# A change to a kernel

A Trainium2 kernel in raw Bass. Each change is traced through the code before it is run; then its result is given, and at the end why.

## The inputs

From the reference program:

~~~python
D_MODEL = 1024
BATCH = 1
SEQ = 1024
DEPTH = 2
DEC_BATCH = 8
DEC_SEQ = 1
PAST_LEN = 1024
PAGE_SIZE = 128
N_MIXERS = 2
N_CONV_LAYERS = (DEPTH + 1) // 2
N_ATTN_LAYERS = DEPTH // 2
CONV_WIDTH = 31
N_HEADS = 16
N_KV_HEADS = 4
HEAD_DIM = D_MODEL // N_HEADS
GROUP = N_HEADS // N_KV_HEADS
ROT_DIM = HEAD_DIM // 4
ROPE_THETA = 500000.0
WINDOW = 128
BLOCK = 128
D_FF = 11 * D_MODEL // 4
FFN_CONV_WIDTH = 3
EPS = 1e-6
kernel_name = "hybrid_conformer_conv_swa_sink_convffn_step"
_drawn_inputs = setup_inputs
def setup_inputs(seed: int = 0) -> dict:
    key = jax.random.key(seed)
    ks = jax.random.split(key, 26)
    def nrm(k, shape, scale=1.0):
        return jax.random.normal(k, shape, jnp.float32) * scale
    buf = min(WINDOW, PAST_LEN)
    qkv_w = (N_HEADS + 2 * N_KV_HEADS) * HEAD_DIM
    return {
        "x_prompt": nrm(ks[0], (BATCH, SEQ, D_MODEL)),
        "x_sample": nrm(ks[1], (DEC_BATCH, DEC_SEQ, D_MODEL)),
        "state_conv": nrm(ks[2], (N_CONV_LAYERS, DEC_BATCH, CONV_WIDTH - 1, D_MODEL), 0.5),
        "cache_k": nrm(ks[3], (N_ATTN_LAYERS, DEC_BATCH, buf, N_KV_HEADS, HEAD_DIM)),
        "cache_v": nrm(ks[4], (N_ATTN_LAYERS, DEC_BATCH, buf, N_KV_HEADS, HEAD_DIM)),
        "state_ffn": nrm(ks[5], (DEPTH, DEC_BATCH, FFN_CONV_WIDTH - 1, D_FF)),
        "norm_mix": 1.0 + nrm(ks[6], (DEPTH, D_MODEL), 0.01),
        "norm_ffn": 1.0 + nrm(ks[7], (DEPTH, D_MODEL), 0.01),
        "norm_final": 1.0 + nrm(ks[8], (D_MODEL,), 0.01),
        "conv_w_pw1": nrm(ks[9], (N_CONV_LAYERS, D_MODEL, 2 * D_MODEL), D_MODEL ** -0.5),
        "conv_b_pw1": nrm(ks[10], (N_CONV_LAYERS, 2 * D_MODEL), 0.01),
        "conv_w_dw": nrm(ks[11], (N_CONV_LAYERS, CONV_WIDTH, D_MODEL), CONV_WIDTH ** -0.5),
        "conv_b_dw": nrm(ks[12], (N_CONV_LAYERS, D_MODEL), 0.01),
        "conv_ln_g": 1.0 + nrm(ks[13], (N_CONV_LAYERS, D_MODEL), 0.01),
        "conv_ln_b": nrm(ks[14], (N_CONV_LAYERS, D_MODEL), 0.01),
        "conv_w_pw2": nrm(ks[15], (N_CONV_LAYERS, D_MODEL, D_MODEL), D_MODEL ** -0.5),
        "conv_b_pw2": nrm(ks[16], (N_CONV_LAYERS, D_MODEL), 0.01),
        "attn_w_qkv": nrm(ks[17], (N_ATTN_LAYERS, D_MODEL, qkv_w), D_MODEL ** -0.5),
        "attn_sinks": nrm(ks[18], (N_ATTN_LAYERS, N_HEADS), 0.5),
        "attn_w_o": nrm(ks[19], (N_ATTN_LAYERS, N_HEADS * HEAD_DIM, D_MODEL), (N_HEADS * HEAD_DIM) ** -0.5),
        "ffn_w_in": nrm(ks[20], (DEPTH, D_MODEL, 2 * D_FF), D_MODEL ** -0.5),
        "ffn_w_dw": nrm(ks[21], (DEPTH, FFN_CONV_WIDTH, D_FF), FFN_CONV_WIDTH ** -0.5),
        "ffn_b_dw": nrm(ks[22], (DEPTH, D_FF), 0.01),
        "ffn_w_down": nrm(ks[23], (DEPTH, D_FF, D_MODEL), D_FF ** -0.5),
    }
def setup_inputs(seed=0):
    import zlib
    import numpy as np
    out = dict(_drawn_inputs(seed))
    spreads = {}
    factors = {'norm_mix': 4.711,
     'norm_ffn': 5.08,
     'norm_final': 34.863,
     'conv_b_pw1': 5.357,
     'conv_b_dw': 4.128,
     'conv_ln_g': 7.02,
     'conv_ln_b': 8.0,
     'conv_b_pw2': 4.699,
     'attn_sinks': 64.0,
     'ffn_b_dw': 8.0}
    for name, (base, spread) in spreads.items():
        noise = np.random.default_rng([zlib.crc32(name.encode()), seed]).standard_normal(out[name].shape)
        drawn = base * np.exp(spread * noise) if base else spread * noise
        out[name] = __import__('jax').numpy.asarray(drawn.astype(out[name].dtype))
    for name, factor in factors.items():
        out[name] = (out[name] * factor).astype(out[name].dtype)
    return out
~~~

## The kernel

This version passes the check below. Parts that the changes do not touch are left out, as marked.

~~~python
from contextlib import ExitStack, contextmanager
import numpy as np
import concourse.bass as bass
from concourse import mybir
F32 = mybir.dt.float32
F32R = mybir.dt.float32r
ALU = mybir.AluOpType
ACT = mybir.ActivationFunctionType
AX = mybir.AxisListType.X
P = 128
D = 1024
KT = D // P
# ... lines 13 to 17 left out
BANK = 512
NB = SEQ // P
F = 2816
FT = F // P
# ... lines 22 to 32 left out
HT = T // 2
QC = HT // 2
KP = KT // 2
ND = 2
NU = 7
FA = FT - ND
UA = NU * FA
MGROUPS = [(4 * g, min(4 * g + 4, FT)) for g in range((FT + 3) // 4)]
UB = KT * len(MGROUPS)
UL = UA + UB
MM_BEFORE = [28, 100]
# ... lines 44 to 108 left out
def build(nc, a):
    ctx = ExitStack()
    with ctx:
# ... lines 112 to 122 left out
        MD = nc.dram_tensor("mid_spill", (FT, P, T), F32, kind="Internal").ap()
        with ExitStack() as s:
            WF = sb("WF", [P, 2, 2, D], F32, s)
        W = sb("W", [P, 2, 2, D], F32R)
        RAW = sb("RAW", [P, 2, D])
        CST = sb("CST", [P, NCONST])
        PAR = sb("PAR", [P, NPAR, KT])
        FPAR = sb("FPAR", [P, 2 * NFR, FT])
# ... lines 131 to 147 left out
        GKEEP = sb("GKEEP", [P, 2, FT, 2 + NS])
# ... lines 149 to 203 left out
        S2W, RAWX = WK[:, 2, HT:HT + BANK], WK[:, 3, 0:BANK]
# ... lines 205 to 215 left out
        def z_slot(f):
            return 0 if (f - ND) % 2 == 0 else 3
        V_SLOT, Y_SLOT = 1, 2
        def unit(part, n, t=W):
            return t[:, n % 4 // 2, part, n % 2 * BANK:(n % 2 + 1) * BANK]
        def quad(l, f, i):
            if i < 3:
                return i, 32 * (l * (FA + UB // 4) + f - ND + 1)
            if (f - ND) % 2 == 0:
                return 3, 32 * (l * (FA // 2 + UB // 4) + (f - ND) // 2 + 1)
            return 4, 32 * (l * (FA // 2) + (f - ND) // 2 + 1)
        def down_quad(l, u):
            q = (0, 2, 1, 3)[u % 4]
            before = FA if q < 3 else FA // 2
            return q, 32 * ((l + 1) * before + l * (UB // 4) + u // 4 + 1)
        def raw_quad(q):
            return RAWX if q == 4 else RAW[:, q // 2, q % 2 * BANK:(q % 2 + 1) * BANK]
# ... lines 233 to 273 left out
        s_mm = sem("dense_done")
# ... lines 275 to 322 left out
        s_q = [sem(f"raw_quarter_loaded{q}") for q in range(5)]
        s_us = sem("weight_sum_ready")
        s_uh = sem("weight_unit_hi")
        s_ul = sem("weight_unit_ready")
        s_ud = sem("product_done")
# ... lines 328 to 393 left out
        HEADS, KV_READY, KV_ROWS = 2 + 2 * KT, 5, 2
        ROW_DMAS, HIST_DMAS, TAP_DMAS = 8, 2, 5
        XBANKS = (1, 4, 2, 5, 6, 7, 1, 4, 2, 5, 6, 7, 2, 5, 6, 7)
        GAINS, TAPS = R_DW * KT, (NPAR - R_DW) * KT
        FROWS = ACC2[:, 0:7 * P].rearrange("p (t n) -> p t n", t=7)
        ROWS = WK[:, 0, 0:4 * P].rearrange("p (t n) -> p t n", t=4)
        XUNITS = [(half, m) for half in range(2) for m in range(KT)]
        def X_PS(u):
            return PS[:, XBANKS[u], :]
        def x_half(t, u):
            half, m = XUNITS[u]
            return t[:, m, half * BANK:(half + 1) * BANK]
        STORES = 13
        s_late_dmas = [0]
        block = ctx.enter_context(nc.Block())
        @block.sync
        def _(sp):
            ready = Count()
            n = [0]
            def load(src_halves, slot):
                if n[0] >= 2:
                    sp.wait_ge(s_w, ready.at(1))
                n[0] += 1
                for h, src in enumerate(src_halves):
                    dst = RAW[h * HD:(h + 1) * HD, slot, :]
                    dst = dst.rearrange("p (k n) -> p k n", k=src.shape[-2])
                    sp.dma_start(dst, src).then_inc(s_raw[slot], 16)
                ready.n += 1
            def halves(w, col):
                return [w[h * HD:(h + 1) * HD, :, bass.ds(col, P)] for h in range(2)]
            w_quads = [a["ffn_w_in"][l].rearrange("(j o p) n -> o p j n", o=2, p=P) for l in range(2)]
            def quarter(signal, q, src):
                for h in range(2):
                    dst = raw_quad(q)[h * HD:(h + 1) * HD, 0:src.shape[1] * P].rearrange("p (k n) -> p k n", k=src.shape[1])
                    sp.dma_start(dst, src[h * HD:(h + 1) * HD]).then_inc(signal, 16)
            def in_quarter(l, f, i):
                q, _ = quad(l, f, i)
                col = f * P + (F if i >= 2 else 0)
                quarter(s_q[q], q, w_quads[l][i % 2, :, :, col:col + P])
            def down_quarter(l, u):
                lo, hi = MGROUPS[u // KT]
                q, _ = down_quad(l, u)
                if u == 0 or u == 1:
                    sp.wait_ge(s_us, 4 * FA * (l + 1) - 1)
                elif u == 2:
                    sp.wait_ge(s_us, 4 * FA * (l + 1))
                elif u == 3:
                    sp.wait_ge(s_ul, l * UL + UA - NU)
                else:
                    sp.wait_ge(s_ul, l * UL + UA + u - 3)
                m = u % KT
                quarter(s_q[q], q, w_dn[l][:, lo:hi, m * P:(m + 1) * P])
            def store_mid(l, f):
                sp.wait_ge(s_m, l * FT + f + 1)
                sp.dma_start(MD[f], MM).then_inc(s_md, 16)
            def load_mid(l, g):
                if g == 0:
                    sp.wait_ge(s_ud, l * UA + UA - NU + 3)
                elif g < 3:
                    sp.wait_ge(s_ud, (l + 1) * UA)
                else:
                    sp.wait_ge(s_mm, MM_BEFORE[l] + KT * (g - 2 if g < 5 else g - 1))
                lo, hi = MGROUPS[g]
                sp.wait_ge(s_md, 16 * (l * FT + hi))
                for t in range(hi - lo):
                    done = l * len([1 for b, e in MGROUPS if e - b > t]) + g
                    if done:
                        sp.wait_ge(s_ml[t], 16 * done)
                    sp.dma_start(MFR[mid_group(g)][:, t, 1, :], MD[lo + t]).then_inc(s_ml[t], 16)
            def gate_rows_out(l):
                sp.wait_ge(s_gkt, 3 * (l + 1))
                sp.dma_start(a["new_ffn_prompt"][l, 0], GROWS[0:2, 0:F]).then_inc(s_gks, 16)
                sp.dma_start(a["new_ffn_sample"][l, :, 1, :], GROWS[2:2 + NS, 0:F]).then_inc(s_gks, 16)
            MM = WK[:, 6, 0:T]
            def ffn(l):
                for f in range(ND):
                    load(halves(w_in[l], f * P), 0)
                    load(halves(w_in[l], f * P + F), 1)
                sp.wait_ge(s_w, ready.at(1))
                in_quarter(l, ND, 0)
                in_quarter(l, ND, 1)
                store_mid(l, 0)
                sp.wait_ge(s_w, ready.at())
                in_quarter(l, ND, 2)
                in_quarter(l, ND, 3)
                sp.wait_ge(s_sum, 2 if l == 0 else 4)
                in_quarter(l, ND + 1, 3)
                store_mid(l, 1)
                for f in range(ND, FT - 1):
                    n = l * FA + f - ND
                    sp.wait_ge(s_us, 4 * n + 3)
                    in_quarter(l, f + 1, 0)
                    in_quarter(l, f + 1, 2)
                    sp.wait_ge(s_us, 4 * n + 4)
                    in_quarter(l, f + 1, 1)
                    if f + 2 < FT:
                        sp.wait_ge(s_ul, l * UL + NU * (f - ND + 1))
                        in_quarter(l, f + 2, 3)
                    store_mid(l, f)
                for u in range(4):
                    down_quarter(l, u)
                load_mid(l, 0)
                store_mid(l, FT - 1)
                for g in range(len(MGROUPS)):
                    if g + 1 < len(MGROUPS):
                        load_mid(l, g + 1)
                    if g == 2:
                        gate_rows_out(l)
                        if l == 0:
                            sp.dma_start(WK[:, 7:9, 0:T], a["const_rope"].rearrange("p (a n) -> p a n", a=2)).then_inc(s_tab, 16)
                    for m in range(KT):
                        u = g * KT + m + 4
                        if u < UB:
                            down_quarter(l, u)
                sp.wait_ge(s_ul, (l + 1) * UL)
            def relay_in(i):
                sp.wait_ge(s_gs, i + 1)
                for g in range(NGR):
                    if i > 0:
                        sp.wait_ge(s_td, NGR * (i - 1) + g + 1)
                    for r in range(NPH):
                        dst = PB[r * PCH:(r + 1) * PCH, :, g, PAD:PAD + SPP].bitcast(F32)
                        src = GS[g * PCH:(g + 1) * PCH, :, (NPH - 1 - r) * SPP:(NPH - r) * SPP].bitcast(F32)
                        sp.dma_start(dst, src).then_inc(s_in[g], 16)
            def last_rows_out():
                for g in range(NGR):
                    sp.wait_ge(s_ev, NGR * (KT - 1) + g + 1)
                    for r in range(NPH // 2):
                        sp.dma_start(conv_rows(KT - 1, g, r), CP[r * PCH:(r + 1) * PCH, g, :]).then_inc(s_out, 16)
            def prompt(half, first, last):
                for b in range(first, last):
                    sp.dma_start(XIN[:, b, :], a["x_prompt"][0, b * P:(b + 1) * P, :]).then_inc(s_x[half], 16)
            def stacked(base, src, signal):
                done, count = 0, src.shape[0]
                while done < count:
                    row = base + done
                    n = min(count - done, P - row % P)
                    sp.dma_start(FROWS[row % P:row % P + n, row // P, :], src[done:done + n]).then_inc(signal, 16)
                    done += n
# ... lines 533 to 548 left out
            for l in range(2):
                b = l * NFR
                stacked((b + FR_W) * FT, a["ffn_w_dw"][l].rearrange("k (f p) -> (k f) p", p=P), s_late)
                stacked((b + FR_B) * FT, a["ffn_b_dw"][l:l + 1].rearrange("k (f p) -> (k f) p", p=P), s_late)
                stacked((b + FR_ST) * FT, a["state_ffn"][l].rearrange("b k (f p) -> (b k f) p", p=P), s_late)
# ... lines 554 to 613 left out
                    sp.wait_ge(s_ya, n_ // 2 + 1)
                sp.dma_start(a["y_prompt"][0, n_ * P:(n_ + 1) * P, :], YOUT[:, n_, :]).then_inc(s_st, 16)
            sp.wait_ge(s_trr, yr.next())
            sp.dma_start(a["y_sample"][:, 0, :], WK[0:NS, 7, 0:D]).then_inc(s_st, 16)
            sp.wait_ge(s_cks, 16 * 2)
            sp.wait_ge(s_gks, 16 * 4)
            sp.wait_ge(s_st, 16 * STORES)
        @block.gpsimd
        def _(pool):
            started, ready, hi = Count(), Count(), Count()
            raw = [Count(), Count()]
            def split(slot, per, free):
                pool.wait_ge(s_raw[slot], raw[slot].next(per))
                if free:
                    pool.wait_ge(s_wstart, started.at())
                started.n += 1
                halve(slot)
            def halve(slot):
                pool.sem_inc(s_go, 1)
                nc.gpsimd.tensor_copy(W[:, slot, 0, :], RAW[:, slot, :]).then_inc(s_hi, hi.up())
                pool.wait_ge(s_hi, hi.at())
                nc.gpsimd.tensor_tensor(W[:, slot, 1, :], RAW[:, slot, :],
                                                  W[:, slot, 0, :].bitcast(F32), ALU.subtract).then_inc(s_w, ready.up())
            def stretch(count, per=32):
                with turns(pool, 0, count // 2, {started: 2, ready: 2, hi: 2, raw[0]: per, raw[1]: per}):
                    split(0, per, True)
                    split(1, per, True)
            def ffn_units(l):
                split(0, 32, True)
                split(1, 32, True)
                split(0, 32, True)
                split(1, 32, True)
                for f in range(ND, FT):
                    if f == ND:
                        units_head(l, f)
                    units_tail(l, f)
                    if f + 1 < FT:
                        units_head(l, f + 1)
                for u in range(UB):
                    down_unit(l, u)
            def minus_hi(l, f, i, src):
# ... lines 655 to 690 stand in the diff
                q, landed = down_quad(l, u)
                pool.wait_ge(s_q[q], landed)
                if u < 4:
                    pool.wait_ge(s_ud, (l + 1) * UA + u - 3)
                else:
                    pool.wait_ge(s_mm, MM_BEFORE[l] + u - 3)
                nc.gpsimd.tensor_copy(unit(0, u)[:, 0:n], raw_quad(q)[:, 0:n]).then_inc(s_uh, 1)
                pool.wait_ge(s_uh, l * UL + UA + u + 1)
                nc.gpsimd.tensor_tensor(unit(1, u)[:, 0:n], raw_quad(q)[:, 0:n], unit(0, u)[:, 0:n].bitcast(F32),
                                        ALU.subtract).then_inc(s_ul, 1)
            def after_units(l):
                pool.wait_ge(s_mm, MM_BEFORE[l] + UB - 2)
                split(0, 32, True)
                pool.wait_ge(s_mm, MM_BEFORE[l] + UB)
                split(1, 32, True)
            nc.gpsimd.memset(COEF[:, :, :], 0.0).then_inc(s_cz, 1)
            split(0, 32, False)
            split(1, 32, True)
            def add_conv(i):
                pool.wait_ge(s_d, i + 1)
                if i == 0:
                    nc.gpsimd.tensor_copy(ACC, CONV[:, 0, :]).then_inc(s_cs, 1)
                    pool.wait_ge(s_sqc, 1)
                    nc.gpsimd.tensor_copy(ACC2[:, :], SQC).then_inc(s_cs, 1)
                    return
                pool.wait_ge(s_cs, 2 * i)
                nc.gpsimd.tensor_tensor(ACC, ACC, CONV[:, i, :], ALU.add).then_inc(s_cs, 1)
                pool.wait_ge(s_sqc, i + 1)
                nc.gpsimd.tensor_tensor(ACC2[:, :], ACC2[:, :], SQC, ALU.add).then_inc(s_cs, 1)
            split(0, 32, True)
            split(1, 32, True)
            for i in range(2, KT):
                split(0, 32, True)
                split(1, 32, True)
                if i == 3:
                    add_conv(0)
                if i >= 3:
                    add_conv(i - 2)
            split(0, 32, True)
            pool.wait_ge(s_raw[1], raw[1].next(32))
            pool.wait_ge(s_td, NGR * (KT - 2) + 1)
# ... lines 732 to 747 left out
        def attention_dve(dve, finish_last_tile, heads_lo):
# ... lines 749 to 756 left out
            def keys_lo(p):
                dve.wait_ge(s_kvh, kvh.next(2 if p == 0 else 1))
                v.tensor_tensor(KR[:, 1, p, P:PADK], WK[:, K_TILE[p], 0:T], KR[:, 0, p, P:PADK].bitcast(F32),
                                        ALU.subtract).then_inc(s_kv, own.up())
# ... lines 761 to 764 left out
            def values_lo():
                v.memset(VR[:, :, 0, :].bitcast(F32), 0.0).then_inc(s_kv, own.up())
                dve.wait_ge(s_kvh, kvh.next(2))
                v.tensor_tensor(VR[:, 1, 1:NB + 1, :].rearrange("p (a b) n -> p a (b n)", b=2), PS[:, 4:8, :],
                                        VR[:, 0, 1:NB + 1, :].rearrange("p (a b) n -> p a (b n)", b=2).bitcast(F32),
                                        ALU.subtract).then_inc(s_kv, own.up())
# ... lines 771 to 774 left out
            def q_lo(n, p):
                dve.wait_ge(s_qh, qh.next())
                v.tensor_tensor(QS[:, p, 1, :].rearrange("p (g n) -> p g n", g=GROUP),
                                       QA[:, p, :, n * P:(n + 1) * P],
                                       QS[:, p, 0, :].rearrange("p (g n) -> p g n", g=GROUP).bitcast(F32), ALU.subtract).then_inc(s_qs, qs.up())
            def stats(n, p, b):
# ... lines 781 to 788 left out
                v.tensor_tensor(by_half(SMALL[:, b, 2, :]), by_half(SMALL[:, b, 1, :]), nsink, ALU.subtract).then_inc(s_nm, nm.up())
            def norm(n, p, b):
                dve.wait_ge(s_ex, ex.next())
                v.tensor_tensor(SMALL[:, b, 5, :], SMALL[:, b, 3, :], SMALL[:, b, 4, :], ALU.add).then_inc(s_small, small.up())
                dve.wait_ge(s_small, small.at())
                v.reciprocal(SMALL[:, b, 6, :], SMALL[:, b, 5, :]).then_inc(s_pd, pn.up())
            def probs_lo():
                dve.wait_ge(s_pth, pth.next())
                v.tensor_tensor(PT[:, 1], PS[:, 4:6, :], PT[:, 0].bitcast(F32), ALU.subtract).then_inc(s_ptl, ptl.up())
# ... lines 798 to 853 left out
            v.tensor_tensor(sn, sn, neg, ALU.add).then_inc(s_small, small.up())
            dve.wait_ge(s_small, small.at())
            v.tensor_tensor(sw, sw, wide(neg), ALU.add).then_inc(s_svx, svx.up())
            dve.wait_ge(s_sa, sa.next())
            v.tensor_reduce(den, sbw, mybir.AxisListType.XY, ALU.add).then_inc(s_small, small.up())
            dve.wait_ge(s_small, small.at())
            v.tensor_tensor(den, den, es, ALU.add).then_inc(s_small, small.up())
            dve.wait_ge(s_small, small.at())
            v.tensor_tensor(den, den, sn, ALU.add).then_inc(s_small, small.up())
# ... lines 863 to 890 left out
        def _(dve):
# ... lines 892 to 896 left out
            sums, root, rec, bc, bcr = (Count() for _ in range(5))
# ... lines 898 to 900 left out
            def split_lo(m, x, gain=None):
                dve.wait_ge(s_hh, hh.next())
                if gain is None:
                    v.tensor_tensor(htile(1, m), x, htile(0, m).bitcast(F32), ALU.subtract).then_inc(s_h, h.up())
                else:
                    v.scalar_tensor_tensor(htile(1, m), x, gain, htile(0, m).bitcast(F32),
                                                 ALU.mult, ALU.subtract).then_inc(s_h, h.up())
            def add_square(o):
                dve.wait_ge(s_sq, sq.next())
                dve.wait_ge(s_acc, acc.at())
                v.tensor_tensor(ACC, ACC, SQ[o], ALU.add).then_inc(s_acc, acc.up())
            def clear_acc():
                if sums.due():
                    dve.wait_ge(s_sum, sums.at())
# ... lines 915 to 918 left out
            def norm_scale():
                sums.n += 1
# ... lines 921 to 928 left out
            def x_add(m, s, bias=None):
                dve.wait_ge(s_mm, mm.next())
                x = chunks(tile(X, m))
                if bias is None:
                    v.tensor_tensor(x, side(s), x, ALU.add).then_inc(s_pr, pr.up())
                else:
                    v.scalar_tensor_tensor(x, side(s), bias, x, ALU.add, ALU.add).then_inc(s_pr, pr.up())
# ... lines 936 to 969 left out
            def first_samples():
# ... lines 971 to 975 left out
                v.tensor_tensor(H[:, 1, :, SEQ:T], xs, H[:, 0, :, SEQ:T].bitcast(F32), ALU.subtract).then_inc(s_xs, 1)
            for u, (half, m) in enumerate(XUNITS):
                dve.wait_ge(s_hh, hh.next())
                lo = v.scalar_tensor_tensor(x_half(H[:, 1], u), X_PS(u), par(m, R_MIX), x_half(H[:, 0], u).bitcast(F32),
                                            ALU.mult, ALU.subtract)
# ... lines 981 to 987 left out
            def first_square(m):
                dve.wait_ge(s_sq, m + 1)
                if acc.due():
                    dve.wait_ge(s_acc, acc.at())
                    v.tensor_tensor(ACC, ACC, SQ[m % 2], ALU.add).then_inc(s_acc, acc.up())
                else:
                    v.tensor_tensor(ACC, SQ[0], SQ[1], ALU.add).then_inc(s_acc, acc.up())
# ... lines 995 to 1015 left out
            def conv_samples(i):
# ... lines 1017 to 1023 left out
                v.tensor_reduce(TM[:, 240:248], TM[:, 0:240].rearrange("p (b k) -> p b k", b=NS), AX, ALU.add).then_inc(s_v, own.up())
                dve.wait_ge(s_v, own.at())
                v.scalar_tensor_tensor(TM[:, 248:256], GL[:, SEQ:T], par(i, R_DW + HIST), TM[:, 240:248],
                                            ALU.mult, ALU.add).then_inc(s_v, own.up())
                dve.wait_ge(s_v, own.at())
                v.tensor_scalar(by_phase(CONV[:, i, :])[:, :, SPP:TPP], phases(TM[:, 248:256]), par(i, R_BDW), None,
                                ALU.add).then_inc(s_smp, 1)
            def shift_tile(i):
                dve.wait_ge(s_out, 16 * NGR * NPH * (i + 1))
                dve.wait_ge(s_smp, i + 1)
                v.tensor_tensor(CONV[:, i, :], CONV[:, i, :], M0, ALU.subtract).then_inc(s_d, 1)
# ... lines 1035 to 1040 left out
            def ffn_parameters():
# ... lines 1042 to 1044 left out
                v.tensor_copy(flat[:, 4 * P:2 * NFR * FT], PS[:, 7, 0:2 * NFR * FT - 4 * P]).then_inc(s_trr, trr.up())
            def glu_lo(i):
# ... lines 1047 to 1050 left out
                v.tensor_tensor(GS[:, 1, 0:SEQ].rearrange("p (r n) -> p r n", r=NPH), phases(GL[:, 0:SEQ]),
                                GS[:, 0, 0:SEQ].rearrange("p (r n) -> p r n", r=NPH).bitcast(F32), ALU.subtract).then_inc(s_gs, 1)
            def lag_tables():
# ... lines 1054 to 1058 left out
                v.tensor_tensor(COEFL[:, :, :].rearrange("p a b -> p (a b)"), table, rounded.bitcast(F32),
                                ALU.subtract).then_inc(s_v, own.up())
# ... lines 1061 to 1068 left out
            for i in range(KT):
                dve.wait_ge(s_mm, mm.next())
# ... lines 1071 to 1080 left out
                else:
# ... lines 1082 to 1084 left out
                    dve.wait_ge(s_mm, mm.next())
# ... lines 1086 to 1090 left out
                v.scalar_tensor_tensor(GL, TA, par(i, R_B1), SIG, ALU.add, ALU.mult).then_inc(s_glu, 1)
# ... lines 1092 to 1126 left out
            v.scalar_tensor_tensor(TOK[:, 0, 0:NB], PS[:, 4, 0:NB], 1.0 / D, TOK[:, 0, 0:NB], ALU.mult, ALU.subtract)
            v.scalar_tensor_tensor(TOK[0:NS, 0, NB:NB + 1], PS[0:NS, 4, NB:NB + 1], 1.0 / D, TOK[0:NS, 0, NB:NB + 1],
                                   ALU.mult, ALU.subtract).then_inc(s_var, 1)
            dve.wait_ge(s_mu, 1)
            def centred(m):
                v.tensor_tensor(CONV[:, m, :], CONV[:, m, :], MU, ALU.subtract).then_inc(s_cg, 1)
# ... lines 1133 to 1143 left out
            for m in range(KT):
# ... lines 1145 to 1149 left out
                v.tensor_tensor(H[:, 1, m, :], LNOUT[m % 3], H[:, 0, m, :].bitcast(F32), ALU.subtract).then_inc(s_h, h.up())
# ... lines 1151 to 1157 left out
            def ffn(l):
                base = l * NFR
                def gate(s, f):
                    dve.wait_ge(s_mm, mm.next())
# ... lines 1162 to 1166 left out
                    v.scalar_tensor_tensor(t, GB[:, 1:1 + SEQ], fpar(f, base + FR_W + 1), t, ALU.mult, ALU.add).then_inc(s_v, own.up())
                    dve.wait_ge(s_v, own.at())
                    v.scalar_tensor_tensor(t, GB[:, 0:SEQ], fpar(f, base + FR_W), t, ALU.mult, ALU.add).then_inc(s_v, own.up())
                    sample_taps(f)
                def sample_taps(f):
# ... lines 1172 to 1174 left out
                    v.scalar_tensor_tensor(t, st[:, 1, :], fpar(f, base + FR_W + 1), t, ALU.mult, ALU.add).then_inc(s_v, own.up())
                    dve.wait_ge(s_v, own.at())
                    v.scalar_tensor_tensor(t, st[:, 0, :], fpar(f, base + FR_W), t, ALU.mult, ALU.add).then_inc(s_gc, gc.up())
                def value(s):
                    dve.wait_ge(s_silu, silu.next())
                    dve.wait_ge(s_mm, mm.next())
# ... lines 1181 to 1186 left out
                def operand_sums(j):
                    e, o = 2 * j, 2 * j + 1
                    first, second = slice(0, HT), slice(HT, T)
                    ge, go = par(e, R_FFN + l), par(o, R_FFN + l)
                    v.tensor_tensor(T1F[:, j, :], X[:, e, second], X[:, e, first], ALU.subtract).then_inc(s_ts, ts.up())
                    dve.wait_ge(s_ta, ta.next())
                    v.scalar_tensor_tensor(T3F[:, j, :], X[:, o, second], go, T2F[:, j, :], ALU.mult, ALU.subtract).then_inc(s_ts, ts.up())
                    dve.wait_ge(s_ts, ts.at())
                    v.scalar_tensor_tensor(T2F[:, j, :], X[:, e, first], ge, T3F[:, j, :], ALU.mult, ALU.add).then_inc(s_ts, ts.up())
                    dve.wait_ge(s_th, th.next())
                    v.scalar_tensor_tensor(T1L[:, j, :], T1F[:, j, :], ge, T1H[:, j, :].bitcast(F32), ALU.mult, ALU.subtract).then_inc(s_tl, 1)
                    dve.wait_ge(s_th, th.next())
                    v.tensor_tensor(T3L[:, j, :], T3F[:, j, :], T3H[:, j, :].bitcast(F32), ALU.subtract).then_inc(s_tl, 1)
                    dve.wait_ge(s_th, th.next())
                    v.tensor_tensor(T2L[:, j, :], T2F[:, j, :], T2H[:, j, :].bitcast(F32), ALU.subtract).then_inc(s_tl, 1)
                def last_operand_sum(j):
                    e, o = 2 * j, 2 * j + 1
                    if j == 0:
                        dve.wait_ge(s_mm, MM_BEFORE[l])
                    out = HF[:, 1, e, HT:T]
                    dve.wait_ge(s_tl, 16 * l + 3 * j + 3)
                    v.tensor_tensor(out, T2H[:, j, :].bitcast(F32), T2L[:, j, :].bitcast(F32), ALU.add).then_inc(s_v, own.up())
                    dve.wait_ge(s_v, own.at())
                    v.scalar_tensor_tensor(out, X[:, o, 0:HT], par(o, R_FFN + l), out, ALU.mult, ALU.subtract).then_inc(s_ts, ts.up())
                def last_operand_lo(j):
                    e = 2 * j
                    dve.wait_ge(s_th, th.next())
                    v.tensor_tensor(H[:, 1, e, HT:T], HF[:, 1, e, HT:T], H[:, 0, e, HT:T].bitcast(F32), ALU.subtract).then_inc(s_tl, 1)
                def taps(f, lo, hi):
                    t = TT[:, lo:hi]
                    dve.wait_ge(s_t2, t2.next())
                    v.scalar_tensor_tensor(t, GB[:, 1 + lo:1 + hi], fpar(f, base + FR_W + 1), t, ALU.mult, ALU.add).then_inc(s_v, own.up())
                    dve.wait_ge(s_v, own.at())
                    return v.scalar_tensor_tensor(t, GB[:, lo:hi], fpar(f, base + FR_W), t, ALU.mult, ALU.add)
                def first_half(f):
                    n, done = l * FA + f - ND, l * UA + NU * (f - ND)
                    y = product(Y_SLOT)
                    dve.wait_ge(s_ud, done + 4)
                    dve.wait_ge(s_p1, n + 1)
                    v.tensor_tensor(y, y, pair_of(S1P), ALU.add).then_inc(s_v, own.up())
                    dve.wait_ge(s_t2, t2.at())
                    dve.wait_ge(s_v, own.at())
# ... lines 1229 to 1239 stand in the diff
                    v.tensor_tensor(vv, vv, pair_of(U2P), ALU.add).then_inc(s_v, own.up())
                    dve.wait_ge(s_v, own.at())
                    v.tensor_tensor(pair_of(GB[:, 2 + HT:2 + T]), vv, pair_of(RS[:, HT:T]), ALU.mult).then_inc(s_gf, 1)
                    dve.wait_ge(s_gf, 2 * n + 2)
                    taps(f, HT, SEQ).then_inc(s_v, own.up())
                    sample_taps(f)
                def values(f):
                    n, done = l * FA + f - ND, l * UA + NU * (f - ND)
                    z, y = product(z_slot(f)), product(Y_SLOT)
                    dve.wait_ge(s_silu, silu.next())
                    dve.wait_ge(s_ud, done + 7)
                    v.tensor_tensor(z, z, pair_of(TT[:, 0:HT]), ALU.mult).then_inc(s_v, own.up())
                    dve.wait_ge(s_v, own.at())
                    dve.wait_ge(s_md, 16 * m_.at())
                    v.tensor_tensor(pair_of(MM[:, 0:HT]), z, pair_of(RS[:, 0:HT]), ALU.mult).then_inc(s_zr, 1)
                    dve.wait_ge(s_silu, silu.next())
                    dve.wait_ge(s_c22, n + 1)
# ... lines 1257 to 1262 stand in the diff
                    v.tensor_tensor(MGR[b][:, t, 1, :], MFR[b][:, t, 1, :], MGR[b][:, t, 0, :].bitcast(F32), ALU.subtract).then_inc(s_mid, 1)
                sums.n += 1
                operand_sums(0)
                token_scale()
                operand_sums(1)
                token_broadcast()
                if l == 0:
                    dve.wait_ge(s_cks, 16 * 2)
                v.memset(GB[:, 0:2], 0.0).then_inc(s_v, own.up())
                dve.wait_ge(s_v, own.at())
                gate(0, 0)
                operand_sums(2)
# ... lines 1275 to 1287 stand in the diff
                        mid_lo(0, 1)
                    values(f)
                mid_lo(0, 2)
                mid_lo(0, 3)
                for g in range(len(MGROUPS) - 1):
                    lo, hi = MGROUPS[g + 1]
                    for m in range(KT):
                        x_add(m, m % 2)
                        if m % 2 == 1 and m // 2 < hi - lo:
                            mid_lo(g + 1, m // 2)
                residual(lambda o: o, None, True, R_MIX + 1 if l == 0 else None)
            ffn(0)
            heads, swapped = Count(), Count()
            v.memset(SW, 0.0).then_inc(s_sz, 1)
            norm_scale()
            dve.wait_ge(s_gks, 16 * 2)
            for j in range(2):
                dve.wait_ge(s_mm, mm.next())
                v.tensor_tensor(chunks(WK[:, 4 + j, 0:T]), side(j), chunks(RS), ALU.mult).then_inc(s_pr, pr.up())
            dve.wait_ge(s_tab, 16)
            v.tensor_tensor(COS, COS, RS, ALU.mult).then_inc(s_v, own.up())
            dve.wait_ge(s_v, own.at())
            v.tensor_tensor(SIN, SIN, RS, ALU.mult).then_inc(s_v, own.up())
            dve.wait_ge(s_v, own.at())
            def raw_heads(t):
                s = t % 2
                dve.wait_ge(s_mm, mm.next())
                if heads.due():
                    dve.wait_ge(s_heads, heads.at())
                v.tensor_copy(chunks(WK[:, 1 + t % 2, 0:T]), side(s)).then_inc(s_pr, pr.up())
            def turn_heads(t):
                if heads.due():
                    dve.wait_ge(s_heads, heads.at())
                dve.wait_ge(s_pr, pr.at())
                v.tensor_tensor(WK[:, 3, 0:T], WK[:, 1 + t % 2, 0:T], COS, ALU.mult).then_inc(s_v, own.up())
            def turned_heads(t):
                R = WK[:, 1 + t % 2, 0:T]
                T1 = WK[:, 3, 0:T]
                dve.wait_ge(s_swap, swapped.next(16 * 4))
                dve.wait_ge(s_v, own.at())
                v.tensor_tensor(R, SW, SIN, ALU.mult).then_inc(s_v, own.up())
                dve.wait_ge(s_v, own.at())
                if t < 2:
                    v.tensor_tensor(WK[:, K_TILE[t], 0:T], T1, R, ALU.add).then_inc(s_heads, heads.up())
# ... lines 1332 to 1335 left out
                for o in range(2):
                    src = slice(o * HD, (o + 1) * HD)
                    v.tensor_tensor(QA[rows, j // 2, 2 * (q % 2) + o, :], T1[src, :], R[src, :], ALU.add).then_inc(s_heads, heads.up())
# ... lines 1339 to 1344 left out
            def heads_lo(m, cols):
                dve.wait_ge(s_hh, hh.next())
                v.tensor_tensor(H[:, 1, m, cols], qt[:, m, cols], H[:, 0, m, cols].bitcast(F32), ALU.subtract).then_inc(s_h, h.up())
# ... lines 1348 to 1360 left out
        def _(act):
# ... lines 1362 to 1373 left out
            hh, h, sums, root = Count(), Count(), Count(), Count()
# ... lines 1375 to 1379 left out
            def roots():
                act.wait_ge(s_sum, sums.next())
# ... lines 1382 to 1384 left out
            def residual(row, gain=None, freed=None):
# ... lines 1386 to 1403 left out
                if freed is not None:
                    act.wait_ge(s_hf, freed)
                    first_sides(0, FIRST)
                    act.wait_ge(s_mm, pr.n + 1)
# ... lines 1408 to 1447 left out
            for s, half in ((0, WK[:, 3, 0:T]), (1, WK[:, 2, 0:T])):
                act.wait_ge(s_mm, s + 1)
# ... lines 1450 to 1527 left out
            def ffn(l):
# ... lines 1529 to 1548 left out
                def unit_hi(f, i):
                    n = NU * (f - ND) + i
                    if i in (0, 3, 6):
                        q, landed = quad(l, f, {0: 0, 3: 1, 6: 3}[i])
                        act.wait_ge(s_q[q], landed)
                        src = raw_quad(q)
                        if n < 2:
                            act.wait_ge(s_mm, MM_BEFORE[l] - 1)
                        elif n < 4:
                            act.wait_ge(s_mm, MM_BEFORE[l])
                        else:
                            act.wait_ge(s_ud, l * UA + n - 3)
                    else:
                        act.wait_ge(s_us, 4 * (l * FA + f - ND) + {1: 1, 2: 2, 4: 3, 5: 4}[i])
                        src = S2W if i == 2 else unit(1, n, WF)
                        if i == 2:
                            if n < 4:
                                act.wait_ge(s_mm, MM_BEFORE[l])
                            else:
                                act.wait_ge(s_ud, l * UA + n - 3)
                    F_(unit(0, n), src, ACT.Copy).then_inc(s_uh, 1)
                def gate_half(f, lo, hi):
                    act.wait_ge(s_gf, 2 * l * FA + gt.next())
# ... lines 1572 to 1578 left out
                def copied(f, i, dst, slot, signal):
                    act.wait_ge(s_ud, l * UA + NU * (f - ND) + i + 1)
# ... lines 1581 to 1596 left out
                unit_hi(ND, 0)
                unit_hi(ND, 1)
                for j in range(KP):
                    last_operand_hi(j)
                unit_hi(ND, 2)
                for f in range(ND, FT):
# ... lines 1603 to 1609 left out
                    if f + 1 < FT:
# ... lines 1611 to 1613 left out
                    if f + 1 < FT:
# ... lines 1615 to 1636 left out
            def take_gate_rows(l, part):
                act.wait_ge(s_gk, 3 * l + part + 1)
                if part == 0:
                    act.wait_ge(s_md, 16 * FT * (l + 1))
# ... lines 1641 to 1663 left out
            act.wait_ge(s_mm, pr.n + 4 + KT)
# ... lines 1665 to 1720 left out
            act.wait_ge(s_rec, sums.n + 1)
# ... lines 1722 to 1838 left out
        def _(pe):
# ... lines 1840 to 1844 left out
            sums, rec, bc, bcr = (Count() for _ in range(4))
# ... lines 1846 to 1852 left out
            def dense(side, slot, wait_h=False, hooks={}, free=False):
# ... lines 1854 to 1869 left out
                last.then_inc(s_mm, mm.up())
            def dense_pair():
# ... lines 1872 to 1874 left out
                for k in range(KT):
                    pe.wait_ge(s_h, h.next())
                    for slot in range(2):
# ... lines 1878 to 1884 left out
                        if k == KT - 1:
                            last.then_inc(s_mm, mm.up())
            def products(l, f):
                n, first = l * FA + f - ND, f == ND
                u0, done0 = l * UL + NU * (f - ND), l * UA + NU * (f - ND)
                z = z_slot(f)
                def run(i, slot, operand, opened, closed):
                    pe.wait_ge(s_ul, u0 + i + 1)
                    w0 = NU * (f - ND) + i
                    for j in range(KP):
                        if first and i in FRESH:
                            pe.wait_ge(s_tl, 16 * l + FRESH[i](j))
                        for q, (wp, hp) in enumerate(PASSES):
                            for c in range(2):
                                last = matmul(PS[:, 2 * slot + c, 0:QC], unit(wp, w0)[:, j * P:(j + 1) * P],
# ... lines 1900 to 1902 left out
                    last.then_inc(s_ud, 1)
# ... lines 1904 to 1906 left out
                elif f == ND + 1:
# ... lines 1908 to 1918 left out
                if not first:
                    pe.wait_ge(s_m, l * FT + f)
# ... lines 1921 to 1927 left out
            def down(l, g, m):
                lo, hi = MGROUPS[g]
                u, side, b = g * KT + m, m % 2, mid_group(g)
                pe.wait_ge(s_ul, l * UL + UA + u + 1)
                if u == 0:
                    assert mm.n == MM_BEFORE[l]
                    pe.wait_ge(s_gf, 2 * (l + 1) * FA)
                    pe.wait_ge(s_zr, (l + 1) * FA - 1)
                if u == 1:
                    pe.wait_ge(s_m, (l + 1) * FT)
                begin_group()
                for t in range(hi - lo):
                    if m == 0:
                        pe.wait_ge(s_mid, l * FT + lo + t + 1)
                    for q, (wp, hp) in enumerate(PASSES):
                        for c in range(NCH):
                            last = matmul(PS[:, 3 * side + c, 0:CH], unit(wp, u)[:, t * P:(t + 1) * P],
                                          MGR[b][:, t, hp, c * CH:(c + 1) * CH],
                                          start=(t == 0 and q == 0), stop=(t == hi - lo - 1 and q == 2))
                last.then_inc(s_mm, mm.up())
            def token_sums():
# ... lines 1949 to 1953 left out
                last.then_inc(s_sum, sums.up())
# ... lines 1955 to 1972 left out
            def turn_unit(u):
# ... lines 1974 to 1976 left out
                before = [o for o in range(u) if XBANKS[o] == XBANKS[u]]
                if before:
                    old = before[-1]
# ... lines 1980 to 2013 left out
            def ffn_rows():
                pe.wait_ge(s_late, 16 * s_late_dmas[0])
                pe.wait_ge(s_coef, 2)
                for t in range(7):
                    n = min(P, 2 * NFR * FT - t * P)
# ... lines 2019 to 2060 left out
            last.then_inc(s_mm, mm.up())
# ... lines 2062 to 2066 left out
            last.then_inc(s_mm, mm.up())
# ... lines 2068 to 2138 left out
            def gate_rows(l, part):
                if part > 0:
                    pe.wait_ge(s_gkt, 3 * l + part)
                for j, f in enumerate(range(8 * part, min(8 * part + 8, FT))):
                    last = transpose(PS[0:2 + NS, 6 + j // 4, (j % 4) * P:(j % 4 + 1) * P], GKEEP[:, l, f, :])
                last.then_inc(s_gk, 1)
            def ffn(l):
# ... lines 2146 to 2149 left out
                for f in range(ND, FT):
# ... lines 2151 to 2182 left out
            for slot in range(2):
# ... lines 2184 to 2187 left out
                last.then_inc(s_mm, mm.up())
# ... lines 2189 to 2195 left out
            for b in range(NB):
                if b == 3:
                    pe.wait_ge(s_root, sums.n + 1)
# ... lines 2199 to 2231 left out
~~~

## The check

Each version is built for the chip and then run in the instruction-level simulator with its race detector on. The run must end, and the outputs must be finite and agree with the reference within bounds. A version can fail by a data race, a semaphore race, a deadlock, NaN or inf, wrong values, a read of memory that it has not written, or a refusal by the build. The simulator fills memory that was never written with NaN and refuses most reads of bytes that still belong to an earlier tile.

## Change 1, to the kernel above

~~~diff
--- before.py
+++ after.py
@@ -655,36 +655,18 @@
                 n = NU * (f - ND) + i
                 pool.wait_ge(s_uh, l * UL + n + 1)
                 nc.gpsimd.tensor_tensor(unit(1, n), src, unit(0, n).bitcast(F32), ALU.subtract).then_inc(s_ul, 1)
-            def raw_of(l, f, i):
-                q, landed = quad(l, f, i)
-                pool.wait_ge(s_q[q], landed)
-                return raw_quad(q)
             def units_head(l, f):
-                n, sums = NU * (f - ND), 4 * (l * FA + f - ND)
-                a11, a21, a22 = raw_of(l, f, 0), raw_of(l, f, 2), raw_of(l, f, 3)
-                minus_hi(l, f, 0, a11)
-                if f == ND:
-                    pool.wait_ge(s_mm, MM_BEFORE[l] - 1)
-                else:
-                    pool.wait_ge(s_ud, l * UA + n + 1 - 3)
-                nc.gpsimd.tensor_tensor(unit(1, n + 1, WF), a21, a22, ALU.add).then_inc(s_us, 1)
-                pool.wait_ge(s_us, sums + 1)
-                pool.wait_ge(s_ul, l * UL + n)
-                nc.gpsimd.tensor_tensor(S2W, unit(1, n + 1, WF), a11, ALU.subtract).then_inc(s_us, 1)
+                n = NU * (f - ND)
+                minus_hi(l, f, 0, raw_quad(quad(l, f, 0)[0]))
+                pool.wait_ge(s_us, 4 * (l * FA + f - ND) + 2)
                 minus_hi(l, f, 1, unit(1, n + 1, WF))
-                pool.wait_ge(s_us, sums + 2)
                 minus_hi(l, f, 2, S2W)
             def units_tail(l, f):
-                n, sums = NU * (f - ND), 4 * (l * FA + f - ND)
-                a11, a12, a21, a22 = (raw_of(l, f, i) for i in range(4))
-                minus_hi(l, f, 3, a12)
-                pool.wait_ge(s_ud, l * UA + n + 4 - 3)
-                nc.gpsimd.tensor_tensor(unit(1, n + 4, WF), a11, a21, ALU.subtract).then_inc(s_us, 1)
+                n = NU * (f - ND)
+                minus_hi(l, f, 3, raw_quad(quad(l, f, 1)[0]))
                 minus_hi(l, f, 4, unit(1, n + 4, WF))
-                pool.wait_ge(s_ud, l * UA + n + 5 - 3)
-                nc.gpsimd.tensor_tensor(unit(1, n + 5, WF), a12, S2W, ALU.subtract).then_inc(s_us, 1)
                 minus_hi(l, f, 5, unit(1, n + 5, WF))
-                minus_hi(l, f, 6, a22)
+                minus_hi(l, f, 6, raw_quad(quad(l, f, 3)[0]))
             def down_unit(l, u):
                 lo, hi = MGROUPS[u // KT]
                 n = (hi - lo) * P
@@ -1229,11 +1211,13 @@
                     v.tensor_tensor(pair_of(GB[:, 2:2 + HT]), y, pair_of(RS[:, 0:HT]), ALU.mult).then_inc(s_gf, 1)
                     dve.wait_ge(s_gf, 2 * n + 1)
                     taps(f, 0, HT).then_inc(s_gc, gc.up())
-                def second_half(f):
+                def upper_half(f):
                     n, done = l * FA + f - ND, l * UA + NU * (f - ND)
                     dve.wait_ge(s_ud, done + 5)
                     dve.wait_ge(s_p5, n + 1)
                     v.tensor_tensor(product(Y_SLOT), product(z_slot(f)), pair_of(S5P), ALU.add).then_inc(s_c22, 1)
+                def second_half(f):
+                    n, done = l * FA + f - ND, l * UA + NU * (f - ND)
                     dve.wait_ge(s_ud, done + 6)
                     dve.wait_ge(s_p6, n + 1)
                     vv = product(V_SLOT)
@@ -1257,6 +1241,30 @@
                     v.tensor_tensor(y, y, pair_of(TT[:, HT:T]), ALU.mult).then_inc(s_v, own.up())
                     dve.wait_ge(s_v, own.at())
                     v.tensor_tensor(pair_of(MM[:, HT:T]), y, pair_of(RS[:, HT:T]), ALU.mult).then_inc(s_m, m_.up())
+                def raw_of(f, i):
+                    q, landed = quad(l, f, i)
+                    dve.wait_ge(s_q[q], landed)
+                    return raw_quad(q)
+                def first_weight_sums(f):
+                    n, before = NU * (f - ND), 4 * (l * FA + f - ND)
+                    a11, a21, a22 = raw_of(f, 0), raw_of(f, 2), raw_of(f, 3)
+                    if f == ND:
+                        dve.wait_ge(s_mm, MM_BEFORE[l] - 1)
+                    else:
+                        dve.wait_ge(s_ud, l * UA + n + 1 - 3)
+                    v.tensor_tensor(unit(1, n + 1, WF), a21, a22, ALU.add).then_inc(s_us, 1)
+                    dve.wait_ge(s_us, before + 1)
+                    if f > ND:
+                        dve.wait_ge(s_ul, l * UL + n - NU + 3)
+                    v.tensor_tensor(S2W, unit(1, n + 1, WF), a11, ALU.subtract).then_inc(s_us, 1)
+                def last_weight_sums(f):
+                    n, before = NU * (f - ND), 4 * (l * FA + f - ND)
+                    a11, a12, a21 = (raw_of(f, i) for i in range(3))
+                    dve.wait_ge(s_ud, l * UA + n + 4 - 3)
+                    v.tensor_tensor(unit(1, n + 4, WF), a11, a21, ALU.subtract).then_inc(s_us, 1)
+                    dve.wait_ge(s_ud, l * UA + n + 5 - 3)
+                    dve.wait_ge(s_us, before + 2)
+                    v.tensor_tensor(unit(1, n + 5, WF), a12, S2W, ALU.subtract).then_inc(s_us, 1)
                 def mid_lo(g, t):
                     dve.wait_ge(s_mh, mh.next())
                     b = mid_group(g)
@@ -1275,13 +1283,18 @@
                 value(1)
                 operand_sums(3)
                 gate(0, 1)
+                first_weight_sums(ND)
                 value(1)
                 for j in range(KP):
                     last_operand_sum(j)
                 for j in range(KP):
                     last_operand_lo(j)
                 for f in range(ND, FT):
+                    last_weight_sums(f)
                     first_half(f)
+                    upper_half(f)
+                    if f + 1 < FT:
+                        first_weight_sums(f + 1)
                     second_half(f)
                     if f == FT - 1:
                         mid_lo(0, 0)
~~~

### Trace

1. The diff in order.
 - Pool `raw_of` goes, and with it Pool's waits on `s_q`.
 - Pool `units_head`: the two sums into `unit(1, n + 1, WF)` and `S2W` go, with their `s_mm`/`s_ud`/`s_ul` waits. One wait on `s_us` at sums+2 now stands before `minus_hi` 1.
 - Pool `units_tail`: the sums into units n+4 and n+5 go, with their `s_ud` waits. `minus_hi` 3 and 6 read `raw_quad` directly.
 - DVE `second_half` is split into `upper_half` (products 5, `s_c22`) and the rest.
 - DVE gains `raw_of`, `first_weight_sums` and `last_weight_sums`, which increment `s_us`.
 - DVE order: `first_weight_sums(ND)` before the last `value(1)`. Per f: `last_weight_sums(f)`, `first_half`, `upper_half`, `first_weight_sums(f+1)`, `second_half`, `values`.

2. Does Pool still read landed raw data? `minus_hi` starts with `pool.wait_ge(s_uh, l * UL + n + 1)`. For i = 0, 3, 6 that increment comes from `unit_hi`, which does `act.wait_ge(s_q[q], landed)` on the same quad. The landing is therefore inherited through Act for each raw quarter that Pool still reads. Closed.

3. Do the in-place units survive? `unit(1, n, WF)` is the F32 name for the lo part that `minus_hi` overwrites. Sum 2 reads unit n+1 on DVE, and Pool overwrites it in `minus_hi` 1 only after `s_us` ≥ sums+2, so the read is over. Units n+4 and n+5 are overwritten after `s_uh` n+5 and n+6, whose `unit_hi` waited for `s_us` +3 and +4. Closed by those waits.

4. Are the sum destinations free? Unit n+1 shares its slot with n-3; `s_ud` ≥ n-2 says product n-3 is done. Unit n+4 shares with n and waits for `s_ud` n+1; unit n+5 shares with n+1 and waits for n+2. Product n+1 itself needed `s_ul` n+2, so `minus_hi` 1 and its source are past. S2W for f+1 waits for `s_ul` at l·UL + (n+7) - 7 + 3 = n+3, which is `minus_hi` 2 of f, the last reader on Pool. Sum 4 of f, the other reader, is earlier on the DVE queue than sum 1 of f+1, and `dve.wait_ge(s_us, before + 1)` on that sum's increment, right before sum 2 of f+1, covers it. Sum 4 waits for `s_us` before+2, so S2W is written. Closed.

5. Do the first trip's waits hold? l = 0: `first_weight_sums(2)` waits for `s_mm` ≥ 27, which precedes `value(1)` at 28. Its quarters come from `in_quarter(l, ND, 0)`, `2` and `3`. SP first passes `store_mid(l, 0)`, needing `s_m` 1, given by the earlier `value(1)`, then `s_w`. None depends on the later DVE call. No cycle.

6. Does the steady trip hang? In trip f, DVE waits in `first_weight_sums(f+1)` for quads 0 and 2, which SP loads after `s_us` 4n+3. `last_weight_sums(f)` is earlier in the same trip. SP must pass `store_mid(l, f-1)`, needing `values(f-1)`, also earlier. Quad 3/4 of f+1 was asked for in SP's trip f-1, after `s_ul` for that f. `s_ud` n+5 equals what `upper_half` already waited for. No cycle.

7. Who releases the raw quarters? SP frees them by `s_us`:
   `sp.wait_ge(s_us, 4 * n + 3)` then `in_quarter(l, f + 1, 0)` and `2`;
   `sp.wait_ge(s_us, 4 * n + 4)` then `in_quarter(l, f + 1, 1)`.
   Before the change these increments came from Pool, behind its own raw reads in program order. Now they come from DVE, so each Pool and Act reader needs its own path.

8. Quad 0 (a11): readers are `unit_hi` 0, `minus_hi` 0, sum 2 and sum 3. Sum 3 waits for `s_ud` n+1. Product 0 waits `pe.wait_ge(s_ul, u0 + i + 1)` = n+1, which is `minus_hi` 0 done, itself after `unit_hi` 0. Closed. Quad 2 (a21): only sums 1 and 3, both DVE. Closed. Quads 3/4 (a22): `in_quarter(l, f + 2, 3)` waits for `s_ul` NU·(f-ND+1), all seven `minus_hi` of f. Closed.

9. Quad 1 (a12): readers are sum 4, `unit_hi(f, 3)` on Act and `minus_hi(f, 3, raw_quad(quad(l, f, 1)[0]))` on Pool. Sum 4 waits for `s_ud` n+1, `s_ud` n+2 and `s_us` before+2. Take f = 2, l = 0, n = 0: `s_us` 4 needs `s_ud` ≥ 2. Product 1 needs `s_ul` ≥ 2. `minus_hi` 3 is the increment that makes `s_ul` 4. Nothing in `s_us` = 4 asks for `s_ul` 4 or for `s_uh` 4.

10. Could another wait give the order? DVE's earlier work is the dense part for f = 2, or trip f-1 after that. `values(f-1)` asks for products up to n and the activations of f-1. Sum 2 asks for `s_ul` n-4, all lower than n+4. On SP, nothing stands between the `s_us` wait and the two `dma_start` calls of `in_quarter(l, f + 1, 1)`, since `quarter` has no wait. Of `s_ul`, the printed `run` lines ask only for u0+i+1; some PE lines and Act's loop order are left out, but the printed chain stops at unit 1. `unit_hi` 3 may start from `s_ud` n, so on a fast schedule it can be early, yet no semaphore makes it precede the load.

11. A middle trip, f = 10, n = 56: `s_us` 36 after `s_ud` 58, hence `s_ul` 58; `minus_hi` 3 gives `s_ul` 60. Same gap. The last trip has it too: `down_quarter` u = 2 uses quad 1 and waits for `s_us` 4·FA, while `minus_hi(FT-1, 3)` may still read. The old Pool order `minus_hi` 3, sum 3, sum 4 had supplied this.

12. Other places: `s_us` now has one incrementing engine, DVE, so each value has one meaning. The DVE operands are SBUF fp32 tiles of all 128 partitions, legal and in one start quadrant. `upper_half` and `second_half` keep their relative order.

13. Forecast: no hang and no build refusal is visible. The fault is SP's DMA into quad 1 against the Act and Pool reads of a12, unordered in every trip. If the DMA wins, values are also wrong, but the detector meets the unordered pair first.

Verdict before the run: it fails with a data race (chance of passing: 8 in 100).

### Result

The version failed with a data race.

~~~text
RaceCondition: Single-core race (core 0)
WRITE(RAW) without proper synchronization with prior op READ(RAW) which is Pool instruction #80, but this WRITE is only synchronized with Pool instructions through #78. The current op is SDMA packets on HWDGE queue of SP (qSPDynamicHW) engines 0,1,2,3,4,5,6,7,8,9,10,11,12,13,14,15 (#239 on engine 0).
Prior Instruction I-1657 :  PL TensorTensor wait:S[weight_unit_hi]>=4 out=[dt.float32r@W_set+3584:[[4096, 128], [1, 512]]] in=[dt.float32@RAW_set+512:[[2048, 128], [1, 512]], dt.float32@W_set+2560:[[4096, 128], [1, 512]]] op=AluOpType.subtract  update:S[weight_unit_ready]++1
Current Instruction I-396 :  SP DMACopy wait:S[weight_sum_ready]>=4 out=[dt.float32@RAW_set+512:[[2048, 64], [128, 4], [1, 128]]] in=[dt.float32@in_ffn_w_in_set+721280:[[5632, 64], [1441792, 4], [1, 128]]] queue=qSPDynamicHW mode=Copy oob_is_err=True cce_op=AluOpType.bypass single_packet=False ant_dge_precooked=False  update:S[raw_quarter_loaded1]+=16
~~~

## Trying a fix

Step 9 found it, and step 11 its twin. Pool #80 (I-1657) is `minus_hi(2, 3)`, waiting for `weight_unit_hi` 4; I-396 is SP's `in_quarter(0, 3, 1)`, admitted by `weight_sum_ready` 4 but synchronized only through Pool #78. SP must also await `s_ul` 4, and `down_quarter` 2 likewise.

~~~diff
--- before.py
+++ after.py
@@ -438,4 +438,5 @@
                 elif u == 2:
                     sp.wait_ge(s_us, 4 * FA * (l + 1))
+                    sp.wait_ge(s_ul, l * UL + UA - NU + 4)
                 elif u == 3:
                     sp.wait_ge(s_ul, l * UL + UA - NU)
@@ -486,4 +487,5 @@
                     in_quarter(l, f + 1, 2)
                     sp.wait_ge(s_us, 4 * n + 4)
+                    sp.wait_ge(s_ul, l * UL + NU * (f - ND) + 4)
                     in_quarter(l, f + 1, 1)
                     if f + 2 < FT:
~~~

The fourth `s_ul` of a trip follows Pool's read of a12, and Pool's `s_uh` wait brings Act's read with it; the kept `s_us` wait covers DVE's sum 4. Unit 3 needs only quarters already requested and earlier products, so SP closes no cycle. The remaining risk is a fault hidden behind this one, such as Act's left-out loop order against the DVE order or another memory reuse that Pool's program order used to cover. Chance of passing: 84 in 100.

The patched version passed the check.

The run shows that the patched version ends with both `s_ul` waits and that the check finds no further fault; it was not run on a chip. The patch cures the fault and keeps the sums on DVE. It gives up a refill of quarter 1 during a12 reads. SP's queue is in order, so at the end of a layer `down_quarter` 3 and `load_mid(l, 0)` stand behind the added wait too. "Unit 3 needs only quarters already requested and earlier products" omits the sums behind `s_us`, which SP had already awaited. That Pool's `s_uh` wait brings Act's read with it rests on Act calling `unit_hi` in unit order, and part of that loop is left out. The `down_quarter` hunk was not tested alone.

## Why change 1 failed

The rule, a refill must follow every reader, comes from the code and the message. In the passing kernel Pool made the `s_us` increment behind `minus_hi(l, f, 3, a12)` in its own queue, over the same partitions, so it covered the a12 reads. A chip can be harmed: the Trainium skill's overview calls unsynchronised access to one memory a real hazard, and late Pool reads would see the next weights.

The trace in hindsight. The forecast was right, and step 9 decided it. Step 11's numbers recount correctly (36, 58, 60).

Three phrases are inexact. The first is in step 10, "`unit_hi` 3 may start from `s_ud` n". In the failing first trip n = 3 falls under `elif n < 4`, so the wait is `s_mm` at `MM_BEFORE[l]`; the phrase holds only for f > ND. Step 4 calls sum 4 "the other reader" of S2W and omits a third, `unit_hi` 2 on Act; `minus_hi` 2 waits for it through `s_uh`, so the step's conclusion stands. In step 1, the `s_q` waits that go are those of `raw_of`; `down_unit` keeps its own.

Steps 9 and 10 lean on left-out lines for the product order and Act's order; the result supports the former. The Act read that step 13 also names is likely a second unordered pair; the patched version orders it through `s_ul`. That version, which only adds waits, ran to the end, so the simulator bears out the "no cycle" of steps 5 and 6.

To carry over. When work moves to another engine, list every wait on the semaphore it increments and ask which other reads and writes the old engine's program order had covered; here `s_us` had also stood for Pool's read of a12.
